# A change to a kernel

A Trainium2 kernel in Tile. Each change is traced through the code before it is run; then its result is given, and at the end why.

## The inputs

From the reference program:

~~~python
D_MODEL = 1024
BATCH = 1
SEQ = 1024
DEPTH = 1
SSM_HEADDIM = 64
SSM_HEADS = 16
SSM_INNER = SSM_HEADS * SSM_HEADDIM
SSM_GROUPS = 2
SSM_HPG = SSM_HEADS // SSM_GROUPS
SSM_STATE = 64
CONV_K = 4
CHUNK = 128
CONV_DIM = SSM_INNER + 2 * SSM_GROUPS * SSM_STATE
ATT_HEADS = 8
ATT_HEADDIM = 128
ATT_INNER = ATT_HEADS * ATT_HEADDIM
Q_BLOCK = 128
N_BRANCHES = 2
EPS = 1e-6
IN_SPLITS = (SSM_INNER, CONV_DIM, SSM_HEADS, ATT_INNER, ATT_INNER, ATT_INNER, ATT_INNER, ATT_HEADS, N_BRANCHES * D_MODEL)
IN_COLS = int(sum(IN_SPLITS))
CHUNK_2 = 64
D_MIX = D_MODEL
HEAD_DIM = 64
ATT_WIDTH = 3 * D_MIX // 8
ATT_HEADS_2 = ATT_WIDTH // HEAD_DIM
ATT_PAST_CHUNKS = 8
ATT_BAND = (ATT_PAST_CHUNKS + 1) * CHUNK_2
REL_CLIP = 128
ML_WIDTH = 3 * D_MIX // 8
ML_HEADS = ML_WIDTH // HEAD_DIM
CONV_WIDTH = 4
GLA_WIDTH = D_MIX - ATT_WIDTH - ML_WIDTH
GLA_HEADS = 4
GLA_DV = GLA_WIDTH // GLA_HEADS
GLA_DK = GLA_DV // 2
GLA_KW = GLA_HEADS * GLA_DK
GLA_RANK = 16
GLA_TAU = 16.0
def setup_inputs(seed=0):
    out = dict(first_inputs(seed))
    for name, value in second_inputs(seed + 1).items():
        if name != "x":
            out[name + "_2"] = value
    return out
def setup_inputs(seed=0):
    import zlib
    import numpy as np
    out = dict(_drawn_inputs(seed))
    spreads = {}
    factors = {'b_ada': 6.868,
     'norm_w': 3.819,
     'conv_b': 8.0,
     'd_skip': 129.427,
     'ssm_norm_w': 5.922,
     'b_gate': 21.34,
     'b_alpha_2': 4.986,
     'rel_bias_2': 8.0,
     'ml_norm_g_2': 3.247}
    for name, (base, spread) in spreads.items():
        noise = np.random.default_rng([zlib.crc32(name.encode()), seed]).standard_normal(out[name].shape)
        drawn = base * np.exp(spread * noise) if base else spread * noise
        out[name] = __import__('jax').numpy.asarray(drawn.astype(out[name].dtype))
    for name, factor in factors.items():
        out[name] = (out[name] * factor).astype(out[name].dtype)
    return out
~~~

## The kernel

This version passes the check below. Parts that the changes do not touch are left out, as marked.

~~~python
from contextlib import ExitStack
import concourse.bass as bass
import concourse.tile as tile
from concourse import mybir
from concourse.masks import make_identity
from concourse._compat import with_exitstack
F32 = mybir.dt.float32
F32R = mybir.dt.float32r
I32 = mybir.dt.int32
RSQ, RSA, RSF = 0x5F1FFFF9 - 2 ** 31, 2.38924456, 0.703952253
RSC = 3.0 / 8 * RSF ** 5
AF = mybir.ActivationFunctionType
# ... lines 13 to 15 left out
P = 128
# ... lines 17 to 20 left out
HOLD = 3
BP = 2
ADA = 6
NP_ = (2, 3, 6, 7)
# ... lines 25 to 35 stand in the diff
D = 1024
KT = D // P
NT = T // P
EPS = 1e-6
NEG = -1e30
def chain(*gens):
    for g in gens:
        yield from g
def blend(ch, fill, rho):
    tc = tf = 0.0
    ch, fill = iter(ch), iter(fill)
    live = [True, True]
    while any(live):
        i = 1 if live[1] and (not live[0] or tf < tc * rho) else 0
        try:
            d = next((ch, fill)[i]) or 0.0
        except StopIteration:
            live[i] = False
            continue
        if i:
            tf += d
# ... lines 57 to 62 stand in the diff
@with_exitstack
def kernel_body(
# ... lines 65 to 69 left out
):
    nc = tc.nc
    V, A, G, PE, SP = nc.vector, nc.scalar, nc.gpsimd, nc.tensor, nc.sync
    cst = ctx.enter_context(tc.tile_pool(name="cst", bufs=1))
# ... lines 74 to 78 left out
    wp = ctx.enter_context(tc.tile_pool(name="wp", bufs=1))
    WID = 266
# ... lines 81 to 83 left out
        return dr.tile(list(shape), F32, name=name)
# ... lines 85 to 96 left out
    G.affine_select(out=tri_u, in_=ones, pattern=[[1, P]], compare_op=ALU.is_ge, fill=0.0,
                    base=0, channel_multiplier=-1)
    G.affine_select(out=sel, in_=ones, pattern=[[0, P]], compare_op=ALU.is_ge, fill=0.0,
                    base=-(P - 1), channel_multiplier=1)
# ... lines 101 to 108 left out
    cols1 = cst.tile([P, P], F32, name="cols1")
# ... lines 110 to 125 left out
        V.tensor_copy(out=dst, in_=pt[:, :n])
# ... lines 127 to 142 left out
        SP.dma_start(out=bias24[:, :16], in_=dt_bias.rearrange("(a h) -> a h", a=1).to_broadcast([P, 16]))
        SP.dma_start(out=bias24[:, 16:], in_=b_f.rearrange("(a h) -> a h", a=1).to_broadcast([P, 8]))
        SP.dma_start(out=aexp, in_=a_log.rearrange("(a h) -> a h", a=1).to_broadcast([P, 16]))
        yield
        run_all(chain(c1, c2))
        A.activation(out=aexp, in_=aexp, func=AF.Exp)
    def tsum(ap):
        return ap.bitcast(F32)
    def split(src, hi, lo, hi_eng="act", lo_eng=None):
        if hi_eng == "act":
            A.activation(out=hi, in_=src, func=AF.Copy)
        else:
            V.tensor_copy(out=hi, in_=src)
        (lo_eng or V).tensor_tensor(out=lo, in0=src, in1=tsum(hi), op=ALU.subtract)
    def rsqrt(dst, src, scale):
        V.tensor_scalar(out=dst, in0=src, scalar1=scale, scalar2=EPS, op0=ALU.mult, op1=ALU.add)
        G.tensor_tensor(out=dst, in0=dst, in1=mhalf[:, :src.shape[-1]], op=ALU.pow)
    def w_view(W):
        return W.rearrange("(k p) n -> p k n", p=P)
    def wload(W, segs):
        n = sum(s[1] for s in segs)
        res = []
        for q in range(2):
            st = wp.tile([P, 4, WID], F32, tag="wst", name="wst", bufs=2)
            hi = wp.tile([P, 4, WID], F32R, tag="whi", name="whi", bufs=4)
# ... lines 168 to 175 left out
    def a_form(w, ci, src, evac):
        cs = slice(ci * P, ci * P + P)
        for half in range(2):
            ts = slice(half * 512, half * 512 + 512)
            pa = acc()
            for k in range(KT):
                hi, lo = w[k // 4]
# ... lines 183 to 204 left out
    xT_d = dram("xT_d", [D, T])
    cs_ = cst.tile([P, KT], F32, name="cs_")
    gate_c = cst.tile([P, KT], F32, name="gate_c")
    sx_stack = ExitStack()
    sx = sx_stack.enter_context(tc.tile_pool(name="sx", bufs=1))
    with tc.tile_pool(name="p0", bufs=1) as p0:
# ... lines 211 to 218 left out
            sq = p0.tile([P, D], F32, tag="sq", name="sq", bufs=1)
# ... lines 220 to 285 left out
        ch = p0.tile([P, KT], F32, name="ch")
        V.tensor_scalar(out=ch, in0=col("c"), scalar1=0.5, scalar2=None, op0=ALU.mult)
        A.activation(out=cs_, in_=ch, func=AF.Tanh)
        V.scalar_tensor_tensor(out=cs_, in0=cs_, scalar=1.0, in1=ch, op0=ALU.add, op1=ALU.mult)
# ... lines 290 to 313 left out
        hp_ = ctx.enter_context(tc.tile_pool(name="hp_", bufs=1, side="right", reuse_waits="tile"))
        hT = [hp_.tile([P, KT, T], F32R, name=f"hT{i}") for i in range(2)]
# ... lines 316 to 318 left out
    if stop <= 0:
        if "hT_d" in (scr or {}):
            with tc.tile_pool(name="dbg", bufs=1) as dbg:
# ... lines 322 to 333 left out
    with tc.tile_pool(name="sc1", bufs=1) as sc:
# ... lines 335 to 345 left out
        V.tensor_scalar(out=cwh, in0=cols1[:, at["conv_b"][0]:at["conv_b"][0] + 50], scalar1=0.5, scalar2=None,
                        op0=ALU.mult)
# ... lines 348 to 597 left out
        V.tensor_copy(out=r8T, in_=pt[0:NT, :P])
        SP.dma_start(out=rss_d, in_=r8T)
# ... lines 600 to 607 left out
    V.tensor_scalar(out=bgh, in0=col("b_gate"), scalar1=0.5, scalar2=None, op0=ALU.mult)
# ... lines 609 to 622 left out
    with tc.tile_pool(name="sc2", bufs=1, reuse_waits="tile") as sc:
# ... lines 624 to 659 left out
        def fox_chain(h):
# ... lines 661 to 664 left out
            def soft(qt):
# ... lines 666 to 670 left out
                W = sc.tile([P, T], F32, tag="W", name="W", bufs=3)
# ... lines 672 to 677 left out
                for b in range(nb):
                    b0, b1 = 512 * b, min(n, 512 * b + 512)
# ... lines 680 to 695 left out
            def value(jq):
# ... lines 697 to 700 left out
                def turn(kp):
                    last = kp == nk // 2 - 1
# ... lines 703 to 718 left out
                def product(kp):
                    last = kp == nk // 2 - 1
# ... lines 721 to 750 left out
        SP.dma_start(out=rb, in_=rss_d.rearrange("(a t) p -> a (t p)", a=1).to_broadcast([P, T]))
        run_all(dense_qk(0))
        run_all(dense_z(0))
        for j in range(4):
            ch = chain(fox_chain(2 * j), fox_chain(2 * j + 1))
            if j < 3:
                fill = chain(dense_qk(j + 1), gate_stage(sc, j, rb), dense_z(j + 1))
            else:
                fill = chain(*[gate_stage(sc, g, rb) for g in range(3, 8 - GLATE)])
# ... lines 760 to 764 left out
    with tc.tile_pool(name="bp", bufs=1, reuse_waits="tile") as bp:
        bT = [bp.tile([P, KT, T], F32R, name=f"bT{i}") for i in range(2)]
        with tc.tile_pool(name="sc3", bufs=1, reuse_waits="tile") as sc:
# ... lines 768 to 776 left out
            def merge(W, src, first):
                for j in range(4):
# ... lines 779 to 784 left out
                    for i in range(2):
                        m = 2 * j + i
                        def ev(half, ts, pa):
# ... lines 788 to 792 left out
                            else:
# ... lines 794 to 796 left out
                                split(mt, bT[0][:, m, ts], bT[1][:, m, ts])
                        yield from a_form(w, i, src, ev)
            run_all(merge(w_proj_ssm, bT, True))
            run_all(merge(w_proj_att, hT, False))
        sc4_stack = ExitStack()
        s4 = sc4_stack.enter_context(tc.tile_pool(name="sc4", bufs=1, side="right", reuse_waits="tile"))
        fo = at["final_norm_w"][0]
        def out_half(half):
            ts = slice(half * 512, half * 512 + 512)
            x2 = {}
# ... lines 807 to 812 stand in the diff
                    m = 2 * j + i
                    cs = slice(i * P, i * P + P)
                    pa = acc()
                    for k in range(KT):
                        hi, lo = w[k // 4]
                        PE.matmul(pa, lhsT=hi[:, k % 4, cs], rhs=bT[0][:, k, ts], start=k == 0, stop=False)
                        PE.matmul(pa, lhsT=hi[:, k % 4, cs], rhs=bT[1][:, k, ts], start=False, stop=False)
# ... lines 820 to 840 stand in the diff
            pt = psb()
            for u, s_ in ((0, s1), (4, s2)):
                for i in range(4):
                    PE.matmul(pt[:, u + i:u + i + 1], lhsT=s_[:, i * P:i * P + P], rhs=ones[:, 0:1], start=True,
                              stop=True)
            v = s4.tile([P, 8], F32, tag="v", name="v", bufs=2)
            w_ = s4.tile([P, 4], F32, tag="w_", name="w_", bufs=2)
            V.tensor_scalar(out=v[:, 0:4], in0=pt[:, 0:4], scalar1=1.0, scalar2=D * EPS, op0=ALU.mult, op1=ALU.add)
            V.reciprocal(out=w_, in_=v[:, 0:4])
            V.tensor_copy(out=v[:, 0:4], in_=pt[:, 0:4])
# ... lines 851 to 867 stand in the diff
                    split(hs, hT[0][:, m, ts], hT[1][:, m, ts], lo_eng=G if m % 3 == 2 else V)
                    pt = psb()
                    for u in range(4):
                        PE.transpose(pt[:, u * P:u * P + P], x2[4 * q + u][:, i * P:i * P + P], idf)
                    xo = s4.tile([P, 512], F32, tag="sq", name="xo", bufs=3)
# ... lines 873 to 879 stand in the diff
            next(h1)
        run_all(blend(norm_half(0), h1, RN[0]))
    if stop <= 3:
        if "hn_d" in (scr or {}):
            with tc.tile_pool(name="dbg", bufs=1) as dbg:
                for k in range(KT):
                    t_ = dbg.tile([P, T], F32, tag="t", name="t_", bufs=2)
                    V.tensor_tensor(out=t_, in0=tsum(hT[0][:, k, :]), in1=tsum(hT[1][:, k, :]), op=ALU.add)
                    SP.dma_start(out=scr["hn_d"][k * P:k * P + P, :], in_=t_)
        return
    y_d = dram("y_d", [D, T])
# ... lines 891 to 893 left out
    gy_d = dram("gy_d", [D, T])
# ... lines 895 to 902 left out
    s5 = ctx.enter_context(tc.tile_pool(name="s5", bufs=1, reuse_waits="tile"))
    bg12 = s5.tile([P, 12], F32, name="bg12")
    SP.dma_start(out=bg12, in_=b_gates_2.to_broadcast([P, 12]))
# ... lines 906 to 908 left out
    V.tensor_scalar(out=mlc, in0=cols2[:, 32:35], scalar1=0.25, scalar2=None, op0=ALU.mult)
    glc = s5.tile([P, 2], F32, name="glc")
    V.tensor_scalar(out=glc, in0=cols2[:, 35:37], scalar1=0.5, scalar2=None, op0=ALU.mult)
    def row_stage():
        return s5.tile([P, 512], F32, tag="t2", name="t2", bufs=3)
    def gate_ml(i):
        w = wload(W2, [(MO + P * i, P), (MG + P * i, P)])
        t1 = s5.tile([P, T], F32, tag="gt1", name="gt1")
        def ev1(half, ts, pa):
            A.activation(out=t1[:, ts], in_=pa, func=AF.Tanh, scale=0.5)
            V.tensor_scalar(out=t1[:, ts], in0=t1[:, ts], scalar1=1.0, scalar2=mlc[:, i:i + 1], op0=ALU.add,
                            op1=ALU.mult)
        yield from a_form(w, 0, hT, ev1)
        def ev2(half, ts, pa):
            t2 = row_stage()
            A.activation(out=t2, in_=pa, func=AF.Tanh, scale=0.5)
            V.scalar_tensor_tensor(out=t2, in0=t2, scalar=1.0, in1=pa, op0=ALU.add, op1=ALU.mult)
            G.tensor_tensor(out=t2, in0=t2, in1=t1[:, ts], op=ALU.mult)
            SP.dma_start(out=gy_d[384 + i * P:384 + i * P + P, ts], in_=t2)
        yield from a_form(w, 1, hT, ev2)
# ... lines 929 to 936 left out
    def gate_att(i, n):
        w = wload(W2, [(OG + P * i, n * P)])
        for u in range(n):
            yield from silu_gate(w, u, P * (i + u), 0.5)
# ... lines 941 to 947 left out
        A.activation(out=vt[:, :n], in_=ap, func=AF.Copy)
        SP.dma_start(out=dst[t * P:t * P + P, a:a + n], in_=vt[:, :n])
    def ev_g1(t, pa):
        V.tensor_tensor(out=gif[:, t, :], in0=pa[:, 238:250], in1=bg12, op=ALU.add)
        V.tensor_copy(out=gaR[:, t, :], in_=pa[:, 250:266])
# ... lines 953 to 955 left out
        A.activation(out=vt[:, :266], in_=pa[:, :266], func=AF.Copy)
        SP.dma_start(out=av_d[t * P:t * P + P, 264:384], in_=vt[:, 0:120])
        SP.dma_start(out=mv_d[t * P:t * P + P, 0:146], in_=vt[:, 120:266])
# ... lines 959 to 962 left out
    def dense_gv():
        w = wload(W2, [(GV, 256)])
        yield from b_form(w, 256, hT, ev_gv)
    def dense_gqk():
        w = wload(W2, [(GQ, P), (GK, P)])
        for i in range(2):
            def ev(half, ts, pa):
                t2 = row_stage()
                A.activation(out=t2, in_=pa, func=AF.Copy, scale=32.0 ** -0.5 if i == 0 else 1.0)
                SP.dma_start(out=gqk_d[i * P:i * P + P, ts], in_=t2)
            yield from a_form(w, i, hT, ev)
# ... lines 974 to 976 left out
    def dense_g3():
        w = wload(W2, [(OV, 264)])
        yield from b_form(w, 264, hT, ev_g3)
    def log1pexp(dst, src, u, q, s2):
        A.activation(out=u, in_=src, func=AF.Abs)
        A.activation(out=u, in_=u, func=AF.Exp, scale=-1.0)
        V.tensor_scalar(out=q, in0=u, scalar1=2.0, scalar2=None, op0=ALU.add)
        V.reciprocal(out=q, in_=q)
        V.tensor_tensor(out=u, in0=u, in1=q, op=ALU.mult)
        V.tensor_tensor(out=s2, in0=u, in1=u, op=ALU.mult)
        V.tensor_scalar(out=q, in0=s2, scalar1=1.0 / 19, scalar2=None, op0=ALU.mult)
        for i in range(8, 0, -1):
            V.scalar_tensor_tensor(out=q, in0=q, scalar=1.0 / (2 * i + 1), in1=s2, op0=ALU.add, op1=ALU.mult)
        V.scalar_tensor_tensor(out=q, in0=q, scalar=1.0, in1=u, op0=ALU.add, op1=ALU.mult)
        V.tensor_scalar(out=dst, in0=q, scalar1=2.0, scalar2=None, op0=ALU.mult)
    def rsqrt_v(dst, src, scale):
        n = src.shape[-1]
        x2, y, a = (s5.tile([P, 6], F32, tag="rsq" + nm, name="rsq" + nm, bufs=1)[:, :n] for nm in "xya")
        V.tensor_scalar(out=x2, in0=src, scalar1=scale, scalar2=EPS, op0=ALU.mult, op1=ALU.add)
        V.tensor_scalar(out=y.bitcast(I32), in0=x2.bitcast(I32), scalar1=-0.5, scalar2=float(RSQ), op0=ALU.mult,
                        op1=ALU.add)
        V.tensor_tensor(out=a, in0=y, in1=y, op=ALU.mult)
        V.tensor_tensor(out=a, in0=a, in1=x2, op=ALU.mult)
        V.scalar_tensor_tensor(out=y, in0=a, scalar=-RSA, in1=y, op0=ALU.add, op1=ALU.mult)
        V.tensor_tensor(out=a, in0=y, in1=y, op=ALU.mult)
        V.tensor_tensor(out=a, in0=a, in1=x2, op=ALU.mult)
        V.scalar_tensor_tensor(out=a, in0=a, scalar=-10.0 / (3 * RSF ** 2), in1=a, op0=ALU.add, op1=ALU.mult)
        V.scalar_tensor_tensor(out=dst, in0=a, scalar=5.0 / RSF ** 4, in1=y, op0=ALU.add, op1=ALU.mult)
    def head_norm(pool, h, n):
        sq = pool.tile([P, n, 64], F32, tag="hsq", name="hsq", bufs=1)
        ssn = pool.tile([P, n], F32, tag="hss", name="hss", bufs=2)
        A.activation(out=sq, in_=h, func=AF.Square)
        V.tensor_reduce(out=ssn, in_=sq, axis=mybir.AxisListType.X, op=ALU.add)
        rsqrt_v(ssn, ssn, 1.0 / 64)
        V.scalar_tensor_tensor(out=h, in0=h, scalar=RSC, in1=ssn.unsqueeze(2).to_broadcast([P, n, 64]), op0=ALU.mult,
                               op1=ALU.mult)
    c2h = s5.tile([P, 24], F32, name="c2h")
    V.tensor_scalar(out=c2h, in0=cols2[:, 8:32], scalar1=0.5, scalar2=None, op0=ALU.mult)
    zrow = s5.tile([P, P], F32, name="zrow")
    G.memset(zrow, 0.0)
    uR = s5.tile([P, NT, 6], F32, name="uR")
    iw = s5.tile([P, NT, 6], F32, name="iw")
    wj = s5.tile([P, NT, 6], F32, name="wj")
    so = s5.tile([P, NT, 6], F32, name="so")
    em = s5.tile([P, NT, 6], F32, name="em")
    def flat(t_):
        return t_.rearrange("p a b -> p (a b)")
    def ml_gates():
        def small(nm):
            return s5.tile([P, NT, 6], F32, tag="mls", name=nm, bufs=7)
        fr, l1 = small("fr"), small("l1")
# ... lines 1028 to 1033 stand in the diff
        bR, bl = small("bR"), small("bl")
# ... lines 1035 to 1050 stand in the diff
        V.tensor_copy(out=flat(ul), in_=pt[:, 0:48])
# ... lines 1052 to 1058 left out
        V.tensor_tensor(out=MR, in0=cR, in1=mp, op=ALU.max)
        V.tensor_tensor(out=iw, in0=mp, in1=MR, op=ALU.subtract)
        A.activation(out=iw, in_=iw, func=AF.Exp)
        V.tensor_tensor(out=wj, in0=uR, in1=Ml, op=ALU.subtract)
        A.activation(out=wj, in_=wj, func=AF.Exp)
        V.tensor_tensor(out=so, in0=mp, in1=Ml, op=ALU.subtract)
# ... lines 1065 to 1075 stand in the diff
    rel = row_stage()[0:6, 0:257]
    SP.dma_start(out=rel, in_=rel_bias_2[0])
    rg = s5.tile([P, T], F32, tag="gt1", name="rg")[0:6, 0:768]
    V.tensor_copy(out=rg[:, 0:512], in_=rel[:, 256:257].to_broadcast([6, 512]))
# ... lines 1080 to 1083 left out
    rc = s5.tile([P, 16], F32, name="rc")
    for i in range(2):
        V.tensor_copy(out=rc[:, 8 * i:8 * i + 6], in_=pt[:, 8 * i:8 * i + 6])
# ... lines 1087 to 1089 left out
    V.tensor_copy(out=rg[:, 511:767], in_=pt[0:6, 0:256])
    SP.dma_start(out=rg_d, in_=rg)
    def store_y(pool, pt, k0, n, cs, gated):
# ... lines 1093 to 1099 left out
        SP.dma_start(out=y_d[k0 * P:(k0 + n) * P, :].rearrange("(i p) t -> p i t", p=P)[:, :, cs], in_=yo)
    def pipe(n, first, pre, main, out):
        for _ in first:
            pass
        for cc in range(n):
            nxt = pre(cc + 1) if cc + 1 < n else iter(())
            for i, d in enumerate(main(cc)):
                yield d
                next(nxt, None)
                if cc and i == 1:
                    yield from out(cc - 1)
# ... lines 1111 to 1126 stand in the diff
    for _ in range(12):
# ... lines 1128 to 1133 stand in the diff
        ebt = sc.tile([P, NT], F32, name="ebt")
        hs4 = sc.tile([P, 4], F32, name="hs4")
        G.memset(hs4, 1.0)
        G.affine_select(out=hs4, in_=hs4, pattern=[[-32, 4]], compare_op=ALU.is_ge, fill=0.0, base=0,
                        channel_multiplier=1)
        G.affine_select(out=hs4, in_=hs4, pattern=[[32, 4]], compare_op=ALU.is_ge, fill=0.0, base=31,
                        channel_multiplier=-1)
        def gla_prep():
            wal = sc.tile([16, P], F32, name="wal")
            SP.dma_start(out=wal, in_=w_alpha_2[0])
            gaT = s5.tile([P, T], F32, tag="gt1", name="gaT")[0:16]
            la = bs.tile([P, T], F32, tag="cv", name="la", bufs=1)
            for half in range(2):
                pt = psb()
# ... lines 1148 to 1158 stand in the diff
            G.tensor_scalar(out=la, in0=la, scalar1=1.0 / 16, scalar2=0.0, op0=ALU.mult, op1=ALU.add)
            m01 = r_[0]
            G.memset(m01, 1.0)
            G.memset(m01.rearrange("p (c l) -> p c l", l=P)[:, :, 0:1], 0.0)
            V.tensor_tensor_scan(out=bq, data0=m01, data1=la, initial=0.0, op0=ALU.mult, op1=ALU.add)
            A.activation(out=ebt, in_=bq.rearrange("p (c l) -> p c l", l=P)[:, :, P - 1:P].rearrange("p c l -> p (c l)"),
                         func=AF.Exp)
# ... lines 1166 to 1181 left out
        def dense_conv(i):
            w = wload(W2, [(MQ + P * i, P), (MK + P * i, P)])
            for ci, ti in ((0, i), (1, 3 + i)):
                raw = bs.tile([P, T + 4], F32, tag="raw", name="raw", bufs=2)
                dst = bs.tile([P, T], F32, tag="cv", name="cv", bufs=1)
                G.memset(raw[:, 0:4], 0.0)
                def ev(half, ts, pa):
                    A.activation(out=raw[:, 4 + half * 512:4 + half * 512 + 512], in_=pa, func=AF.Copy)
                yield from a_form(w, ci, hT, ev)
                A.activation(out=dst, in_=raw[:, 4:], func=AF.Copy, scale=c2h[:, 18 + ti:19 + ti])
                for j in range(3):
                    V.scalar_tensor_tensor(out=dst, in0=raw[:, 1 + j:1 + j + T],
                                           scalar=c2h[:, 6 * j + ti:6 * j + ti + 1], in1=dst, op0=ALU.mult,
                                           op1=ALU.add)
                A.activation(out=raw[:, 4:], in_=dst, func=AF.Tanh)
                V.scalar_tensor_tensor(out=dst, in0=raw[:, 4:], scalar=1.0, in1=dst, op0=ALU.add, op1=ALU.mult)
                SP.dma_start(out=mqk_d[ti * P:ti * P + P, :], in_=dst)
        gl = {}
        def gla_pre(cc):
            cs = slice(cc * P, cc * P + P)
# ... lines 1202 to 1245 left out
        def gla_main(cc):
# ... lines 1247 to 1283 left out
            if cc < NT - 1:
                for h in range(4):
                    r = slice(32 * h, 32 * h + 32)
                    c_ = slice(64 * h, 64 * h + 64)
# ... lines 1288 to 1293 left out
        def gla_out(cc):
# ... lines 1295 to 1298 left out
            store_y(sc, pt, 6, 2, slice(cc * P, cc * P + P), True)
# ... lines 1300 to 1314 stand in the diff
    def dense_band(p):
        w = wload(W2, [(OQ + P * p, P), (OK_ + P * p, P)])
        QS = [bs.tile([P, T], F32R, tag="QS", name="QS", bufs=QK) for _ in range(2)]
        KH = [bs.tile([P, T], F32R, tag="KH", name="KH", bufs=QK) for _ in range(2)]
        KL = [bs.tile([P, T], F32R, tag="KL", name="KL", bufs=QK) for _ in range(2)]
        stk[p] = (QS, KH, KL)
        def evq(half, ts, pa):
            for e in range(2):
                me, ot = slice(64 * e, 64 * e + 64), slice(64 - 64 * e, 128 - 64 * e)
                A.activation(out=QS[e][me, ts], in_=pa[me, :], func=AF.Copy, scale=0.125)
                V.scalar_tensor_tensor(out=QS[e][ot, ts], in0=pa[me, :], scalar=0.125, in1=tsum(QS[e][me, ts]),
                                       op0=ALU.mult, op1=ALU.subtract)
        yield from a_form(w, 0, hT, evq)
        def evk(half, ts, pa):
            for e in range(2):
                me, ot = slice(64 * e, 64 * e + 64), slice(64 - 64 * e, 128 - 64 * e)
                A.activation(out=KH[e][me, ts], in_=pa[me, :], func=AF.Copy)
                A.activation(out=KH[e][ot, ts], in_=pa[me, :], func=AF.Copy)
                V.tensor_tensor(out=KL[e][me, ts], in0=pa[me, :], in1=tsum(KH[e][me, ts]), op=ALU.subtract)
                V.tensor_tensor(out=KL[e][ot, ts], in0=pa[me, :], in1=tsum(KH[e][me, ts]), op=ALU.subtract)
# ... lines 1335 to 1341 stand in the diff
        for a, b in ((0, 512), (512, 640)):
            pt = psb()
            PE.matmul(pt[:, :b - a], lhsT=flip, rhs=hk[:, a:b], start=True, stop=True)
# ... lines 1345 to 1349 left out
    def band_prep(pool, p):
        for e in range(2):
            bias_table(pool, 2 * p + e)
        vh = pool.tile([P, NT, P], F32R, tag="vh", name="vh")
        vl = pool.tile([P, NT, P], F32R, tag="vl", name="vl")
        for q in range(2):
            vf = wp.tile([P, 4, WID], F32, tag="wst", name="wst", bufs=2)
            r = slice(4 * q, 4 * q + 4)
            SP.dma_start(out=vf[:, :, :P], in_=av_d.rearrange("(t p) c -> p t c", p=P)[:, r, P * p:P * p + P])
            split(vf[:, :, :P], vh[:, r, :], vl[:, r, :])
        pv[p] = vh, vl
        yield 0.0
    with tc.tile_pool(name="s6", bufs=1, reuse_waits="tile") as sc:
# ... lines 1363 to 1372 left out
        def ml_pre(cc):
            cs = slice(cc * P, cc * P + P)
            v2 = va[cc % 2]
            qk = sc.tile([P, 6, P], F32, tag="qk", name="qk", bufs=2)
            SP.dma_start(out=qk, in_=mqk_d.rearrange("(i p) t -> p i t", p=P)[:, :, cs])
            SP.dma_start(out=v2[:, :, 0:64], in_=mv_d[cs, :].rearrange("t (h d) -> t h d", h=6))
            L = sc.tile([P, 6, P], F32, tag="L", name="L", bufs=2)
            SP.dma_start(out=L, in_=nm_d[6 * cc:6 * cc + 6, :].unsqueeze(0).to_broadcast([P, 6, P]))
            yield
            for h in range(6):
                V.scalar_tensor_tensor(out=L[:, h, :], in0=L[:, h, :], scalar=uR[:, cc, h:h + 1], in1=msk,
                                       op0=ALU.add, op1=ALU.min)
                if h == 2:
                    yield
            A.activation(out=L, in_=L, func=AF.Exp)
            vw = sc.tile([P, 6, 66], F32, tag="vw", name="vw", bufs=2)
            G.tensor_tensor(out=vw, in0=v2, in1=wj[:, cc].unsqueeze(2).to_broadcast([P, 6, 66]), op=ALU.mult)
            ml[cc] = qk, v2, L, vw
        def ml_main(cc):
# ... lines 1392 to 1444 left out
        def ml_out(cc):
            hm = ml[cc]
            pt = psb()
            for i in range(3):
# ... lines 1449 to 1466 stand in the diff
                qsl = slice(qt * P, qt * P + P)
                rows[qt] = [sc.tile([P, 640], F32, tag="W", name="W", bufs=WB) for _ in range(2)]
                mx = [sc.tile([P, 4], F32, tag="mx", name="mx", bufs=4) for _ in range(2)]
                nb = (n + 511) // 512
                for b in range(nb):
                    b0, b1 = 512 * b, min(n, 512 * b + 512)
                    w_ = b1 - b0
                    for e in range(2):
# ... lines 1475 to 1477 left out
                        PE.matmul(so_, lhsT=QS[e][:, qsl], rhs=KH[e][:, k0 + b0:k0 + b1], start=True, stop=False)
                        PE.matmul(so_, lhsT=QS[e][:, qsl], rhs=KL[e][:, k0 + b0:k0 + b1], start=False, stop=True)
                        V.tensor_tensor_reduce(out=rows[qt][e][:, b0:b1], in0=so_,
                                               in1=tb[2 * p + e][:, 640 - n + b0:640 - n + b1], scale=-1.0,
                                               scalar=mx[e][:, 0:1] if b else -NEG * 10, op0=ALU.add, op1=ALU.min,
                                               accum_out=mx[e][:, b:b + 1])
                        if b == 0:
# ... lines 1485 to 1490 stand in the diff
                    V.tensor_scalar(out=W[:, :n], in0=W[:, :n], scalar1=m[:, 3:4], scalar2=None, op0=ALU.mult)
                yield 0.2
            def value(qt):
                nk = min(5, qt + 1)
                kg0 = qt + 1 - nk
                qsl = slice(qt * P, qt * P + P)
# ... lines 1497 to 1499 left out
                steps = list(range(0, nk, 2))
# ... lines 1501 to 1511 left out
                def product(kp):
                    ph, pl = pp[kp]
                    for u in range(min(2, nk - kp)):
                        kb = kp + u
                        r = slice(u * 256, u * 256 + 256)
# ... lines 1517 to 1519 left out
                for i in range(len(steps) + 1):
                    if i < len(steps):
                        turn(steps[i])
                        yield 0.43
# ... lines 1524 to 1554 stand in the diff
                    kk = k % 4
                    po = pa[:, 256 * i:256 * i + 256]
                    PE.matmul(po, lhsT=hT[0][:, k, ts], rhs=hi[:, kk, :256], start=k == 0, stop=False)
# ... lines 1558 to 1564 stand in the diff
            for g in (0, 1):
                wg[g] = wload(WO, [(256 * g, 256)])
            for t in order(2):
                res = []
                yield from proj(t, (0, 1), res)
                pa, xr = res
                V.tensor_tensor(out=xr, in0=xr, in1=pa, op=ALU.add)
                SP.dma_start(out=x4_d[t * P:t * P + P, :], in_=xr)
                sq = row_stage()
                A.activation(out=sq, in_=xr, func=AF.Square, accum_out=fss[:, t:t + 1])
                yield
        fss = sc.tile([P, NT], F32, name="fss")
        fg = s5.tile([P, D], F32, tag="gt1", name="fg")
        def fin_b():
# ... lines 1579 to 1581 left out
            for t in range(NT):
                res = []
                yield from proj(t, (2, 3), res)
                pa, xr = res
                x4 = sc.tile([P, 512], F32, tag="W", name="x4", bufs=WB)
                SP.dma_start(out=x4, in_=x4_d[t * P:t * P + P, :])
                V.tensor_tensor(out=xr, in0=xr, in1=pa, op=ALU.add)
                sq = row_stage()
                r = sc.tile([P, 1], F32, tag="r", name="r", bufs=2)
                A.activation(out=sq, in_=xr, func=AF.Square, accum_out=r)
# ... lines 1592 to 1594 left out
                                       op1=ALU.mult)
                V.scalar_tensor_tensor(out=xr, in0=xr, scalar=r, in1=fg[:, 512:], op0=ALU.mult, op1=ALU.mult)
# ... lines 1597 to 1619 stand in the diff
        "b_gates_2", "conv_w_2", "w_alpha_2", "b_alpha_2", "rel_bias_2", "ml_norm_g_2", "gla_norm_g_2", "w_out_2",
        "final_g_2"]
_OUTS = [((1, 1024, 1024), "float32")]
def kernel(**inputs):
# ... lines 1624 to 1630 left out
    for name in _INS:
        a = _np.ascontiguousarray(inputs[name])
        arrays[f"in_{name}_dram"] = a
        args.append(nc.dram_tensor(f"in_{name}_dram", a.shape, _mybir.dt.from_np(a.dtype), kind="ExternalInput").ap())
    for i, (shape, dtype) in enumerate(_OUTS):
        dt = _mybir.dt.from_np(_np.dtype(dtype))
        args.append(nc.dram_tensor(f"out_{i}_dram", shape, dt, kind="ExternalOutput").ap())
# ... lines 1638 to 1641 left out
~~~

## The check

Each version is built for the chip and then run in the instruction-level simulator with its race detector on. The run must end, and the outputs must be finite and agree with the reference within bounds. A version can fail by a data race, a semaphore race, a deadlock, NaN or inf, wrong values, a read of memory that it has not written, or a refusal by the build. The simulator fills memory that was never written with NaN and refuses most reads of bytes that still belong to an earlier tile. Tile gives a tile its slot at its first write; tiles of one tag take their slots in the order in which the code first writes them, while other ready work may be reordered; a deadlock over slots is found when the kernel is built.

## Change 1, to the kernel above

~~~diff
--- before.py
+++ after.py
@@ -25,11 +25,15 @@
 GLATE = 2
 RG = 1.8
 RM = 1.6
-RN = (1.0, 1.0)
-RB = (1.0, 0.9, 2.0, 1.0)
+YM = 3.0
+RP = 1.5
+RN = (1.5, 1.5)
+YV = 3.0
+RB = (1.0, 3.0, 1.0, 3.0, 1.5)
+YC = 0.5
 QK = 2
 WB = 4
-YA = 2
+YA = 4
 REV = True
 HORD = (1, 0) if REV else (0, 1)
 T = 1024
@@ -57,6 +61,34 @@
         else:
             tc += d
         yield d
+class Stream:
+    def __init__(self, *items):
+        self.items, self.cur, self.left = list(items), None, 0
+    def __iter__(self):
+        return self
+    def __next__(self):
+        while True:
+            if self.cur is None:
+                if not self.items:
+                    raise StopIteration
+                self.cur = iter(self.items.pop(0)())
+            try:
+                return next(self.cur)
+            except StopIteration:
+                self.cur = None
+    def until(self, n):
+        while len(self.items) > n or (len(self.items) == n and self.cur is not None):
+            if next(self, 0.0) is None:
+                pass
+def stage(ch, fill, rho):
+    tc = tf = 0.0
+    for d in ch:
+        tc += d or 0.0
+        while tf < tc * rho:
+            e = next(fill, None)
+            if e is None:
+                break
+            tf += e
 def run_all(g):
     for _ in g:
         pass
@@ -807,6 +839,22 @@
             s1 = s4.tile([P, 512], F32, tag="s1", name="s1", bufs=1)
             s2 = s4.tile([P, 512], F32, tag="s2", name="s2", bufs=1)
             done[half] = x2, s1, s2
+            wait = []
+            def end(m, pa):
+                x2[m] = s4.tile([P, 512], F32, tag="x2", name="x2", bufs=9)
+                SP.dma_start(out=x2[m], in_=xT_d[m * P:m * P + P, ts])
+                V.scalar_tensor_tensor(out=x2[m], in0=pa, scalar=gate_c[:, m:m + 1], in1=x2[m], op0=ALU.mult,
+                                       op1=ALU.add)
+                fw = cols1[:, fo + m:fo + m + 1]
+                if m == 0:
+                    A.activation(out=s1, in_=x2[m], func=AF.Square)
+                    A.activation(out=s2, in_=x2[m], func=AF.Square, scale=fw)
+                else:
+                    for s_, e_, sc_ in ((s1, V, 1.0), (s2, G, fw)):
+                        sq = s4.tile([P, 512], F32, tag="sq", name="sq", bufs=3)
+                        A.activation(out=sq, in_=x2[m], func=AF.Square, scale=sc_)
+                        e_.tensor_tensor(out=s_, in0=s_, in1=sq, op=ALU.add)
+                G.tensor_scalar(out=x2[m], in0=x2[m], scalar1=fw, scalar2=0.0, op0=ALU.mult, op1=ALU.add)
             for j in range(4):
                 w = wload(w_out, [(256 * j, 256)])
                 for i in range(2):
@@ -820,21 +868,12 @@
                         PE.matmul(pa, lhsT=lo[:, k % 4, cs], rhs=bT[0][:, k, ts], start=False, stop=k == KT - 1)
                         if k < KT - 1:
                             yield 0.64
-                    x2[m] = s4.tile([P, 512], F32, tag="x2", name="x2", bufs=9)
-                    SP.dma_start(out=x2[m], in_=xT_d[m * P:m * P + P, ts])
-                    V.scalar_tensor_tensor(out=x2[m], in0=pa, scalar=gate_c[:, m:m + 1], in1=x2[m], op0=ALU.mult,
-                                           op1=ALU.add)
-                    fw = cols1[:, fo + m:fo + m + 1]
-                    if m == 0:
-                        A.activation(out=s1, in_=x2[m], func=AF.Square)
-                        A.activation(out=s2, in_=x2[m], func=AF.Square, scale=fw)
-                    else:
-                        for s_, e_, sc_ in ((s1, V, 1.0), (s2, G, fw)):
-                            sq = s4.tile([P, 512], F32, tag="sq", name="sq", bufs=3)
-                            A.activation(out=sq, in_=x2[m], func=AF.Square, scale=sc_)
-                            e_.tensor_tensor(out=s_, in0=s_, in1=sq, op=ALU.add)
-                    G.tensor_scalar(out=x2[m], in0=x2[m], scalar1=fw, scalar2=0.0, op0=ALU.mult, op1=ALU.add)
+                    wait.append((m, pa))
+                    while wait and (half == 0 or wait[0][0] <= step[0]):
+                        end(*wait.pop(0))
                     yield 0.64
+            while wait:
+                end(*wait.pop(0))
         def norm_half(half):
             ts = slice(half * 512, half * 512 + 512)
             x2, s1, s2 = done[half]
@@ -851,17 +890,17 @@
             V.scalar_tensor_tensor(out=v[:, 4:8], in0=pt[:, 4:8], scalar=float(D), in1=w_, op0=ALU.mult, op1=ALU.mult)
             rsqrt(v, v, 1.0 / D)
             V.tensor_tensor(out=v[:, 4:8], in0=v[:, 4:8], in1=v[:, 0:4], op=ALU.mult)
-            yield 2.0
+            yield YV
             pr = psb()
             for i in range(4):
                 dg = s4.tile([P, P], F32, tag="dg", name="dg", bufs=2)
                 V.tensor_scalar(out=dg, in0=idf, scalar1=v[:, 4 + i:5 + i], scalar2=None, op0=ALU.mult)
                 PE.matmul(pr[:, i * P:i * P + P], lhsT=ones, rhs=dg, start=True, stop=True)
             yield 1.0
-            for i in range(4):
-                t = half * 4 + i
-                for q in range(2):
-                    m = 2 * i + q
+            for q in range(2):
+                for i in range(4):
+                    t = half * 4 + i
+                    m = 4 * q + i
                     hs = s4.tile([P, 512], F32, tag="hs", name="hs", bufs=2)
                     V.scalar_tensor_tensor(out=hs, in0=x2[m], scalar=cols2[:, m:m + 1], in1=pr, op0=ALU.mult,
                                            op1=ALU.mult)
@@ -873,7 +912,8 @@
                     A.activation(out=xo, in_=pt, func=AF.Copy, scale=v[:, i:i + 1])
                     SP.dma_start(out=x3_d[t * P:t * P + P, q * 512:q * 512 + 512], in_=xo)
                     yield 1.0
-        done = {}
+                step[0] += 4
+        done, step = {}, [0]
         h1 = out_half(1)
         run_all(out_half(0))
         for _ in range(7):
@@ -1028,6 +1068,7 @@
         V.tensor_copy(out=fr, in_=gif[:, :, 6:12])
         log1pexp(flat(l1), flat(fr), flat(small("u_")), flat(small("q_")), flat(small("s_")))
         V.scalar_tensor_tensor(out=fr, in0=fr, scalar=0.0, in1=l1, op0=ALU.min, op1=ALU.subtract)
+        yield YM
         pt = psb()
         PE.matmul(pt[:, :48], lhsT=tri_u, rhs=flat(fr), start=True, stop=True)
         PE.matmul(pt[:, 48:96], lhsT=ones, rhs=flat(fr), start=True, stop=True)
@@ -1035,16 +1076,19 @@
         V.tensor_copy(out=flat(bR), in_=pt[:, 0:48])
         V.tensor_copy(out=flat(bl), in_=pt[:, 48:96])
         V.tensor_tensor(out=uR, in0=gif[:, :, 0:6], in1=bR, op=ALU.subtract)
+        yield YM
         pt = psb()
         PE.transpose(pt[0:48, 0:P], flat(uR), idf)
-        uT = s5.tile([48, P], F32, name="uT")
+        uT = s5.tile([48, P], F32, tag="uT", name="uT")
         V.tensor_copy(out=uT, in_=pt[0:48, 0:P])
         cu = s5.tile([48, P], F32, name="cu")
         V.tensor_tensor_scan(out=cu, data0=zrow[0:48, :], data1=uT, initial=-3.0e38, op0=ALU.add, op1=ALU.max)
+        yield YM
         pt = psb()
         PE.transpose(pt[:, 0:48], cu, idf[:48, :48])
         cR = small("cR")
         V.tensor_copy(out=flat(cR), in_=pt[:, 0:48])
+        yield YM
         pt = psb()
         PE.matmul(pt[:, 0:48], lhsT=sel, rhs=flat(cR), start=True, stop=True)
         ul = small("ul")
@@ -1065,11 +1109,13 @@
         A.activation(out=so, in_=so, func=AF.Exp)
         V.tensor_tensor(out=em, in0=bR, in1=MR, op=ALU.add)
         A.activation(out=em, in_=em, func=AF.Exp, scale=-1.0)
+        yield YM
         pt = psb()
         PE.transpose(pt[0:48, 0:P], flat(MR), idf)
-        nMT = s5.tile([48, P], F32, name="nMT")
+        nMT = s5.tile([48, P], F32, tag="uT", name="nMT")
         V.tensor_scalar(out=nMT, in0=pt[0:48, 0:P], scalar1=-1.0, scalar2=None, op0=ALU.mult)
         SP.dma_start(out=nm_d, in_=nMT)
+        yield YM
     flip = s5.tile([P, P], F32, name="flip")
     G.affine_select(out=flip, in_=ones, pattern=[[1, P]], compare_op=ALU.is_equal, fill=0.0, base=-(P - 1),
                     channel_multiplier=1)
@@ -1111,16 +1157,6 @@
             for _ in nxt:
                 pass
         yield from out(n - 1)
-    def SG():
-        return dense_g3(),
-    def SM():
-        return dense_band(0), gate_att(0, 2), band_prep(sq, 0), gate_ml(0)
-    def SB0():
-        return band_prep(sc, 1), dense_band(1), gate_ml(1)
-    def SB1():
-        return band_prep(sq, 2), dense_band(2), gate_att(2, 1)
-    def SB2():
-        return gate_ml(2),
     w1 = wload(W2, [(MV + 146, 238), (MI, 12), (GA, 16)])
     w2 = wload(W2, [(OV + 264, 120), (MV, 146)])
     fill = chain(b_form(w1, 266, hT, ev_g1, ts_=range(4)), b_form(w2, 266, hT, ev_g2, ts_=range(4)))
@@ -1128,6 +1164,10 @@
         next(fill)
     run_all(blend(norm_half(1), fill, RN[1]))
     sc4_stack.close()
+    fill = Stream(lambda: dense_conv(0), lambda: dense_conv(1), lambda: dense_conv(2), dense_g3,
+                  lambda: gate_att(0, 2), lambda: dense_band(0), lambda: band_prep(sq, 0), lambda: gate_ml(0),
+                  lambda: gate_ml(1), lambda: band_prep(sc, 1), lambda: gate_att(2, 1), lambda: gate_ml(2),
+                  lambda: band_prep(sq, 2))
     with tc.tile_pool(name="s7", bufs=1, reuse_waits="tile") as sc:
         bs = sc
         bq = sc.tile([P, T], F32, name="bq")
@@ -1148,11 +1188,13 @@
                 for i in range(4):
                     PE.transpose(pt[0:16, i * P:i * P + P], gaR[:, half * 4 + i, :], idf)
                 V.tensor_copy(out=gaT[:, half * 512:half * 512 + 512], in_=pt[0:16, :])
+                yield 0.43
             for half in range(2):
                 ts = slice(half * 512, half * 512 + 512)
                 pt = psb()
                 PE.matmul(pt, lhsT=wal, rhs=gaT[:, ts], start=True, stop=True)
                 A.activation(out=la[:, ts], in_=pt, func=AF.Identity, bias=cols2[:, 37:38])
+                yield 0.85
             r_ = [bs.tile([P, T + 4], F32, tag="raw", name="raw", bufs=2)[:, :T] for _ in range(2)]
             log1pexp(bq, la, bq, r_[0], r_[1])
             V.scalar_tensor_tensor(out=la, in0=la, scalar=0.0, in1=bq, op0=ALU.min, op1=ALU.subtract)
@@ -1300,15 +1342,12 @@
             yield 0.21
         tt = range(4, 8)
         run_all(chain(b_form(w1, 266, hT, ev_g1, ts_=tt), b_form(w2, 266, hT, ev_g2, ts_=tt)))
-        run_all(dense_gqk())
-        gla_prep()
-        ml_gates()
-        run_all(dense_gv())
         first = gla_pre(0)
+        run_all(blend(chain(gla_prep(), ml_gates()), chain(dense_gqk(), dense_gv()), RP))
         next(first)
         run_all(gate_gla())
-        run_all(blend(pipe(NT, first, gla_pre, gla_main, gla_out),
-                      chain(dense_conv(0), dense_conv(1), dense_conv(2), *SG()), RG))
+        stage(pipe(NT, first, gla_pre, gla_main, gla_out), fill, RG)
+        fill.until(9)
     sq = ctx.enter_context(tc.tile_pool(name="sq", bufs=1, reuse_waits="tile"))
     bs = sq
     stk = {}
@@ -1335,7 +1374,7 @@
         yield from a_form(w, 1, hT, evk)
     tb = {}
     def bias_table(pool, h):
-        hk = sc.tile([P, 640], F32, tag="W", name="hk", bufs=WB)
+        hk = sc.tile([P, 640], F32, tag="xr", name="hk", bufs=2)
         row = rg_d[h:h + 1, 0:640]
         SP.dma_start(out=hk, in_=bass.AP(tensor=row.tensor, offset=row.offset, ap=[[1, P], [1, 640]]))
         t_ = pool.tile([P, 640], F32, tag="tb", name="tb", bufs=2)
@@ -1449,18 +1488,17 @@
                 PE.transpose(pt[:, i * P:i * P + P], hm[:, 2 * i:2 * i + 2, :].rearrange("p h d -> p (h d)"), idf)
             store_y(sc, pt, 3, 3, slice(cc * P, cc * P + P), False)
             yield 0.32
-        run_all(blend(pipe(NT, ml_pre(0), ml_pre, ml_main, ml_out), chain(*SM()), RM))
+        stage(pipe(NT, ml_pre(0), ml_pre, ml_main, ml_out), fill, RM)
+        fill.until(6)
     with tc.tile_pool(name="s8", bufs=1, reuse_waits="tile") as sc:
-        ys = {}
+        ys, count = {}, {}
         def order(p):
-            return list(reversed(range(NT))) if REV and p == 2 else list(range(NT))
-        def put(qt):
-            cs = slice(qt * P, qt * P + P)
-            split(ys[qt], hT[0][:, 2, cs], hT[1][:, 2, cs])
+            return list(range(NT))
         def band(p):
             QS, KH, KL = stk[p]
             vh, vl = pv[p]
             rows, op = {}, order(p)
+            count[p] = 0
             def soft(qt):
                 n = P * min(5, qt + 1)
                 k0 = (qt + 1) * P - n
@@ -1485,6 +1523,7 @@
                             yield w_ / 1200
                 for e in range(2):
                     W, m = rows[qt][e], mx[e]
+                    count[p] += e
                     A.activation(out=W[:, :n], in_=W[:, :n], func=AF.Exp, scale=-1.0, bias=m[:, nb - 1:nb],
                                  accum_out=m[:, 2:3])
                     V.reciprocal(out=m[:, 3:4], in_=m[:, 2:3])
@@ -1524,31 +1563,32 @@
                     if i:
                         product(steps[i - 1])
                         yield 0.64
-                sa = sc.tile([P, P], F32, tag="sa", name="sa", bufs=HOLD + 1)
+                sa = sc.tile([P, P], F32, tag="sa", name="sa", bufs=3)
                 SP.dma_start(out=sa, in_=gy_d[P * p:P * p + P, qsl])
                 for e in range(2):
                     r = slice(64 * e, 64 * e + 64)
                     V.tensor_tensor(out=sa[r, :], in0=sa[r, :], in1=oo[r, P * e:P * e + P], op=ALU.mult)
                 if p < 2:
                     SP.dma_start(out=y_d[P * p:P * p + P, qsl], in_=sa)
-                ys[qt] = sa
-            def part(a, b, end=None):
-                if a == 0:
-                    yield from soft(op[0])
-                for i in range(a, b):
-                    if i + 1 < NT:
-                        yield from soft(op[i + 1])
-                    yield from value(op[i])
-                    if end:
-                        end(op[i])
-            return part
+                else:
+                    split(sa, hT[0][:, 2, qsl], hT[1][:, 2, qsl])
+            yield from soft(op[0])
+            for i in range(NT):
+                if i + 1 < NT:
+                    yield from soft(op[i + 1])
+                yield from value(op[i])
+        def softs(p, b):
+            for d in b:
+                yield d
+                if count[p] == NT:
+                    return
         x4_d = dram("x4_d", [T, 512])
         WO = w_out_2[0]
         wg = {}
         def proj(t, cols, res):
             ts = slice(t * P, t * P + P)
             pa = acc()
-            ks_ = [0, 1, 6, 7, 3, 4, 5, 2]
+            ks_ = YK + [2]
             for i, g in enumerate(cols):
                 for k in ks_:
                     hi, lo = wg[g][k // 4]
@@ -1558,7 +1598,7 @@
                     PE.matmul(po, lhsT=hT[0][:, k, ts], rhs=lo[:, kk, :256], start=False, stop=False)
                     PE.matmul(po, lhsT=hT[1][:, k, ts], rhs=hi[:, kk, :256], start=False, stop=k == 2)
                     yield 0.32
-            xr = sc.tile([P, 512], F32, tag="xr", name="xr", bufs=2)
+            xr = sc.tile([P, 640], F32, tag="xr", name="xr", bufs=2)[:, :512]
             SP.dma_start(out=xr, in_=x3_d[ts, 256 * cols[0]:256 * cols[0] + 512])
             res[:] = pa, xr
         def fin_a():
@@ -1597,23 +1637,27 @@
                 SP.dma_start(out=out[0, t * P:t * P + P, 0:512], in_=x4)
                 SP.dma_start(out=out[0, t * P:t * P + P, 512:1024], in_=xr)
                 yield
-        run_all(blend(band(0)(0, NT), chain(*SB0()), RB[0]))
-        run_all(blend(band(1)(0, NT), chain(*SB1()), RB[1]))
-        last = band(2)
-        run_all(blend(last(0, HOLD), chain(*SB2()), RB[2]))
-        for k in (0, 1, 3, 4, 5, 6, 7):
-            ya = sc.tile([P, T], F32, tag="ya", name="ya", bufs=YA)
-            SP.dma_start(out=ya, in_=y_d[k * P:k * P + P, :])
-            if k in (3, 4, 5):
-                yg = s5.tile([P, T], F32, tag="gt1", name="yg")
-                SP.dma_start(out=yg, in_=gy_d[k * P:k * P + P, :])
-                V.tensor_tensor(out=ya, in0=ya, in1=yg, op=ALU.mult)
-            for half in HORD:
+        YK = [6, 7, 3, 4, 5, 0, 1]
+        def merged():
+            for half in range(2):
                 ts = slice(512 * half, 512 * half + 512)
-                split(ya[:, ts], hT[0][:, k, ts], hT[1][:, k, ts], lo_eng=G if k % 2 else V)
-        for qt in order(2)[:HOLD]:
-            put(qt)
-        run_all(blend(last(HOLD, NT, put), fin_a(), RB[3]))
+                for k in YK:
+                    ya = sc.tile([P, 512], F32, tag="ya", name="ya", bufs=YA)
+                    SP.dma_start(out=ya, in_=y_d[k * P:k * P + P, ts])
+                    if k in (3, 4, 5):
+                        yg = row_stage()
+                        SP.dma_start(out=yg, in_=gy_d[k * P:k * P + P, ts])
+                        V.tensor_tensor(out=ya, in0=ya, in1=yg, op=ALU.mult)
+                    split(ya, hT[0][:, k, ts], hT[1][:, k, ts], lo_eng=G if k % 2 else V)
+                    yield YC
+        b0, b1, b2 = (band(p) for p in range(3))
+        stage(softs(0, b0), fill, RB[0])
+        fill.until(3)
+        run_all(blend(b0, dense_band(1), RB[1]))
+        stage(softs(1, b1), fill, RB[2])
+        fill.until(0)
+        run_all(blend(b1, dense_band(2), RB[3]))
+        run_all(blend(b2, chain(merged(), fin_a()), RB[4]))
         run_all(fin_b())
 _INS = ["x", "c", "w_ada", "b_ada", "norm_w", "w_in", "conv_w", "conv_b", "dt_bias", "a_log", "d_skip",
         "ssm_norm_w", "b_f", "b_gate", "w_proj_ssm", "w_proj_att", "w_out", "final_norm_w", "norm_g_2", "w_in_2",
~~~

### Trace

1. Hunks in order.
   - Constants: YM, RP, YV and YC are new. RN and RB change, and `YA` goes 2→4.
   - `Stream` and `stage` are new generators and touch no memory.
   - `out_half`: the tail becomes `end(m, pa)`, deferred for half 1. Tags are x2 (9), sq (3) and acc.
   - `norm_half`: loop order is q then i, with `step[0] += 4` per q.
   - `ml_gates`: yields are added; `uT` and `nMT` share tag "uT".
   - SG/SM/SB* are replaced by `fill = Stream(...)` with 13 items.
   - `gla_prep` becomes a generator, blended with `dense_gqk`/`dense_gv`.
   - `hk` moves to tag "xr" (640 columns, 2 bufs).
   - s7, s6 and s8 use `stage` and `fill.until(n)`.
   - `band` is one generator. For p==2 it splits `sa` straight into `hT[..][:, 2, qsl]`. `merged` loads y by halves, and `proj` uses `YK + [2]`.

2. Deferred `end`. For half 0 it runs at once. For half 1 it needs `wait[0][0] <= step[0]`. Half 0 holds 8 of 9 x2 slots. m=0 takes the ninth with step 0; m=1 needs a freed slot. In the q=0 loop, `hs` reads x2[0..3] and the transposes read `x2[4 * q + u]`, again 0..3, so all four are finished when step becomes 4. Then m=1..4 may be written, exactly four slots. m=5..7 wait for step 8, or for the final `while wait`, before `norm_half(1)` reads them. Every x2[m] is written.

3. Do held `pa` banks lock against norm work? Before step reaches 4, tc is 3+1+4=8, so h1 gets about 12 units beyond its seven initial steps. At 5.12 per m, m=1 and 2 are pending and m=3 is accumulating. The acc count is left out. A `pa` beyond the acc count would wait for `end(1)`, which waits for x2[0], which waits for transposes using psb banks. None of those asks for an acc bank, and ready transposes may be scheduled first, so there is no cycle.

4. s1/s2 have bufs=1. Half 1's m==0 write needs `norm_half(0)`'s ones-matmuls to finish. Those are emitted before the first `yield YV`, while h1 has made only seven of m=0's eight steps. `pr` and each `pt` need two psb banks. The row/column indices `m = 4 * q + i` and `t = half * 4 + i` cover all 8 tiles and all 8 stores once.

5. `ml_gates`: each added yield stands before a fresh `pt = psb()`, after the earlier pt was copied out. `uT` is last read by the scan producing `cu`; `nMT` is first written after that. The single slot serves both.

6. `gla_prep` against `dense_gqk`. The former order finished `dense_gqk` first. Now gla_prep's tail is emitted at tc=2.56, well before gqk_d is fully stored. Does that tail read gqk_d? Printed lines read gaR, gaT, wal, idf, cols2, la, bq and r_, and not gqk_d. `next(first)` for gla_pre(0) still follows the whole blend. gaR and gif are complete from the preceding run_all. gaT takes gt1, which the dense fillers do not use. Nothing printed fails here.

7. `Stream.until(n)`. When len==n and cur ends, `__next__` pops the next item and runs it to its first yield.
   - until(9): four items complete (conv 0..2, g3), and gate_att(0,2) is started, which uses s5 and wp and is already defined.
   - until(6): through band_prep(sq,0), gate_ml(0) started.
   - until(3): through band_prep(sc,1), gate_att(2,1) started.
   - until(0): all finished; the default 0.0 absorbs exhaustion.

   A started item holds one weight pair. dense_band(1) takes another, within whi bufs=4.

8. Could a stage run too far? In s7, dense_band(0) must not start, since its name and `sq` are bound later. Taking 0.64 per k as in `out_half`, conv is about 61, g3 about 21 and gate_att about 20: roughly 103, or 57 GLA units at RG=1.8. In s6, band_prep(sc,1) must not begin: roughly 82 units precede it at RM=1.6, against about 61 in the old filler list. The main-loop costs are left out. The older lists at the same ratios were shorter, so a margin seems present, but it is not closed by a printed line.

9. Data needs of the stream. mqk_d needs conv 0..2, done by until(9). band(0) and band(1) read gy_d rows 0..255, from gate_att(0,2), done by until(6). band(2) needs gate_att(2,1), done by until(0). merged needs gate_ml 0..2, also until(0). tb and pv for p=1 come by until(3), for p=2 by until(0). `band(p)` reads stk[p] only on its first next: b1 starts after dense_band(1) completes, b2 after dense_band(2).

10. `softs`: `count[p] += e` reaches 8 in soft(7), and the return follows the `yield 0.2`. All QS/KH/KL reads are emitted by then, so dense_band(1), reusing QK=2 slots, follows its predecessor's readers. b0 is not closed by leaving the for loop; value(6) and value(7) remain and run in the blend.

11. hT overwrite: `merged` and band 2 write hT only after dense_band(2) and all fill items, hT's last readers as h. Tile orders those overlaps.

12. Does `fin_a` read column 2 before band 2 writes it? Emission order decides it.
   - soft costs 0.41, 0.63, 0.84, then 1.05; value costs 1.07, 1.07, 2.14, 2.14, then 3.21.
   - tc at value(t)'s last yield, before the split: 2.11, 4.02, 7.21, 10.41, 14.67, 18.93, 23.20, 26.41 for t=0..7.
   - Filler: merged is 14×0.5=7, proj is 16×0.32=5.12. The first k=2 matmul of tile t is emitted at tf=9.24+5.12t, which needs tf < 1.5·tc.
   - t=0: 9.24 against 3.17. t=4: 29.7 against 22.0. t=6: 39.96 against 34.8. t=7: 45.1 against 39.6.

   The read never overtakes; `ks_ = YK + [2]` puts it last, and merged has written all other k.

13. merged slots: ya 4×2 KiB equals the old 2×4 KiB; yg uses row_stage's 512 columns, matching. `split(..., lo_eng=G)` has SBUF operands only. sa goes to 3 slots. xr at 640 columns adds 1 KiB in s8, offset partly by sa; in s6 xr adds 5 KiB while hk leaves the larger W tag. The total cannot be formed.

14. Weighing: no printed line yields a certain fault. The riskiest new access is fin_a's k=2 read of hT against band 2's split, closed by the counts of step 12. Left open are the stage lengths of step 8. The forecast is a pass.

Verdict before the run: it passes the check (chance of passing: 77 in 100).

### Result

The version read memory that it had not written, or went out of bounds.

~~~text
RuntimeError: Attempt to read data for psum tensor acc_16763 (id: 914) accessed memory that's potentially conflicting with
  - acc_16354 (line 118, id: 892)
~~~

## Trying a fix

The message refuses a read for acc_16763 (id 914) of bytes that still belong to acc_16354 (id 892, line 118). The likely site is `proj`. The change sets `ks_ = YK + [2]`, so k runs 6, 7, 3, 4, 5, 0, 1, 2, while the first product keeps `start=k == 0`. Before, k=0 came first. Now the first fifteen matmuls of each column group carry no start and accumulate onto a fresh `pa` whose bytes are an earlier tile's; the start at k=0 would then discard those five k. The repair has to open each group at the first k in `ks_`. Tying start to `ks_[0]` keeps the new order; moving 0 forward would undo it. `stop=k == 2` still names the last k, and `fin_b` uses the same `proj`.

~~~diff
--- before.py
+++ after.py
@@ -1595,5 +1595,5 @@
                     kk = k % 4
                     po = pa[:, 256 * i:256 * i + 256]
-                    PE.matmul(po, lhsT=hT[0][:, k, ts], rhs=hi[:, kk, :256], start=k == 0, stop=False)
+                    PE.matmul(po, lhsT=hT[0][:, k, ts], rhs=hi[:, kk, :256], start=k == ks_[0], stop=False)
                     PE.matmul(po, lhsT=hT[0][:, k, ts], rhs=lo[:, kk, :256], start=False, stop=False)
                     PE.matmul(po, lhsT=hT[1][:, k, ts], rhs=hi[:, kk, :256], start=False, stop=k == 2)
~~~

Each group now starts at k=6 with an overwrite and ends at k=2, so no accumulation touches an earlier tile's bytes and all eight k are summed. The second group's start clears the bank's bits only after the first group has ended, so the first sums stay. No space or slot count changes. The remaining risk is a hidden second fault, in the stage lengths; the build already got through. Chance of passing: 90 in 100.

The patched version passed the check.

The pass confirms that the flag in `proj` was the fault, which the try had named only as the likely site; the patched version was not run on a chip. The patch cures it: each group opens at the first k of `ks_`, and the new order, the overlap and every wait stay as the change wrote them. No second fault showed, and the start flags in `out_half` fit its ascending loop. One clause of the try holds for the first column group alone: that group's start at k=0 clears the written bits of the whole bank, so the second group's product at k=6 overwrites instead of adding to an earlier tile's bytes. Its own start at k=0 still discards the five k before it.

## Why change 1 failed

By the Trainium skill's PSUM page, a matmul without `first_mm` adds where the written bit is set, and one with it clears the bits and overwrites. Before the change `ks_` was `[0, 1, 6, 7, 3, 4, 5, 2]`, so the flag at k=0 opened the group. On a chip the failing version would keep only k=0, 1 and 2, with no error raised (not run).

The trace in hindsight. What step 12 says is true, but it looked too narrowly. It asked whether column 2 of hT was written in time and closed with "`ks_ = YK + [2]` puts it last, and merged has written all other k". That looked at the end of the group, where `stop=k == 2` still fits, and not at its start. The line `start=k == 0` stands a few lines below `ks_` in `proj`, printed in the kernel's listing and not in the diff, and YK begins with 6; running the first trip by hand gives start=False. Step 1 listed `YK + [2]` but not the flags tied to the order.

Step 14 then named the hT read as the riskiest access, although the PSUM group in the same loop was the one broken. Its "no printed line yields a certain fault" is false, since `start=k == 0` and the new `ks_` are both printed. Two slips had no part in the fault: step 1 calls `Stream` and `stage` generators, though one is an iterator class and the other a plain function, and step 5 puts each added yield before a `pt = psb()`, though the last `yield YM` ends `ml_gates`. The emission counts of step 12 and the item counts of step 7 hold on a recount.

To carry over. When a change reorders the list that an accumulation loop walks, evaluate the start and stop conditions on the first and last element of the new list; a start flag tied to a fixed index such as `k == 0` holds only while that index comes first.
